# A change to a kernel

A Trainium2 kernel in raw Bass. Each change is traced through the code before it is run; then its result is given, and at the end why.

## The inputs

From the reference program:

~~~python
D_MODEL = 1024
BATCH = 1
SEQ = 256
DEPTH = 2
N_META = 16
BLOCK = 128
PAD = BLOCK - N_META
ROPE_THETA = 10000.0
NORM_EPS = 1e-6
MASK_VALUE = -1e30
MLA_HEADS = 8
MLA_Q_LORA = 256
MLA_KV_LORA = 128
MLA_NOPE = 64
MLA_ROPE = 32
MLA_V = 64
MLA_QK = MLA_NOPE + MLA_ROPE
SB_HEADS = 8
SB_HEAD_DIM = 64
DIFF_HEADS = 4
DIFF_HEAD_DIM = 64
DIFF_V_DIM = 2 * DIFF_HEAD_DIM
N_BRANCHES = 3
MLA_OUT = MLA_HEADS * MLA_V
SB_OUT = SB_HEADS * SB_HEAD_DIM
DIFF_QK = DIFF_HEADS * 2 * DIFF_HEAD_DIM
DIFF_OUT = DIFF_HEADS * DIFF_V_DIM
BRANCH_WIDTH = MLA_OUT + SB_OUT + DIFF_OUT
D_FF = 4 * D_MODEL
IN_SIZES = (MLA_Q_LORA, MLA_KV_LORA, MLA_ROPE,
            SB_OUT, SB_OUT, SB_OUT,
            DIFF_QK, DIFF_QK, DIFF_OUT,
            N_BRANCHES * D_MODEL)
IN_COLS = sum(IN_SIZES)
GRID_W = 64
CTX_LEN = 256
N_MIXERS = 4
MIX_RET, MIX_NAT, MIX_POOL, MIX_SWA = 0, 1, 2, 3
N_RET = len(range(MIX_RET, DEPTH, N_MIXERS))
N_NAT = len(range(MIX_NAT, DEPTH, N_MIXERS))
def setup_inputs(seed=0):
    out = dict(first_inputs(seed))
    for name, value in second_inputs(seed + 1).items():
        if name != "x":
            out[name + "_2"] = value
    return out
def setup_inputs(seed=0):
    import zlib
    import numpy as np
    out = dict(_drawn_inputs(seed))
    spreads = {}
    factors = {'ln1_g': 2.728,
     'mla_cq_norm_g': 8.0,
     'mla_ckv_norm_g': 8.0,
     'mla_q_norm_g': 8.0,
     'mla_k_norm_g': 8.0,
     'diff_q_norm_g': 5.307,
     'diff_k_norm_g': 5.942,
     'diff_lambda': 3.595,
     'diff_out_norm_g': 5.27,
     'gate_b': 8.0,
     'b_mod_2': 8.0,
     'norm_g_2': 8.0,
     'ret_gn_g_2': 8.0,
     'nat_rpb_2': 64.0,
     'final_norm_g_2': 8.575}
    for name, (base, spread) in spreads.items():
        noise = np.random.default_rng([zlib.crc32(name.encode()), seed]).standard_normal(out[name].shape)
        drawn = base * np.exp(spread * noise) if base else spread * noise
        out[name] = jnp.asarray(drawn.astype(out[name].dtype))
    for name, factor in factors.items():
        out[name] = (out[name] * factor).astype(out[name].dtype)
    return out
~~~

## The kernel

This version passes the check below. Parts that the changes do not touch are left out, as marked.

~~~python
from contextlib import ExitStack, contextmanager
import math
import numpy as np
import concourse.bass as bass
from concourse import mybir
F32 = mybir.dt.float32
F32R = mybir.dt.float32r
ACT = mybir.ActivationFunctionType
ALU = mybir.AluOpType
AX = mybir.AxisListType.X
P = 128
D = 1024
NC = D // P
NX, NM, NCTX = 256, 16, 256
T1 = NX + NM
T2 = NX + NCTX
# ... lines 17 to 28 left out
RAW, AHEAD, BANKS = 4, 3, 4
# ... lines 30 to 61 left out
    at = (0,) + cuts + (n,)
# ... lines 63 to 68 left out
class Count:
    def __init__(self):
        self.static, self.reg, self.per, self.entry = 0, None, 0, 0
    def add(self, n=1):
        self.static += n
# ... lines 74 to 76 left out
    def slot(self, n, ahead=0):
        assert self.reg is None or self.per % n == 0
        return (self.static + ahead) % n
    def round(self, n):
        s = self.static // n
        return s if self.reg is None or not self.per else self.reg * (self.per // n) + s
class Lane:
# ... lines 84 to 87 left out
    def count(self, sem):
        return self.seen.setdefault(sem.name, Count())
    def take(self, sem, n=1, lag=0):
        c = self.count(sem)
        c.add(n)
        if c.reg is not None or c.static > lag:
            self.eng.wait_ge(sem, c.value(lag))
    def settle(self, sem):
        c = self.count(sem)
        if c.reg is not None or c.static:
            self.eng.wait_ge(sem, c.value())
# ... lines 99 to 111 left out
def build_program(nc, t):
    ctx = ExitStack()
    with ctx:
# ... lines 115 to 131 left out
        sq = sb("sq", 2 * T2)
        tmp = sb("tmp", 2 * T2)
# ... lines 134 to 144 left out
        def ar(name, at, floats, dt=F32):
# ... lines 146 to 192 left out
        bank_free = [sem(f"bank_evacuated{i}") for i in range(BANKS)]
# ... lines 194 to 202 left out
        part_d, part_hi, part_lo = (sem(n) for n in ("hidden_ready", "hidden_hi_ready", "hidden_lo_ready"))
# ... lines 204 to 220 left out
        n_panels = t["panels"].shape[0]
        def width1(layer):
            return NX if layer == DEPTH - 1 else T1
        def wait_tiles(lane):
            for b in range(BANKS):
                k = (lane.tile.static - b + BANKS - 1) // BANKS
                if k > 0:
                    lane.eng.wait_ge(bank_free[b], k)
# ... lines 229 to 231 left out
        def _(sp):
# ... lines 233 to 235 left out
            for s in range(2):
                sp.dma_start(raw[:, s * PW:(s + 1) * PW], t["panels"][s, :, :]).then_inc(landed[s], 16)
            sp.dma_start(con[:, C_ROW:C_N], t["con"][:, C_ROW:C_N]).then_inc(tables_in, 16)
            for s in range(2, RAW):
                sp.dma_start(raw[:, s * PW:(s + 1) * PW], t["panels"][s, :, :]).then_inc(landed[s], 16)
            trips = n_panels // RAW - 1
            with sp.Fori(0, trips) as i:
                for s in range(RAW):
                    sp.wait_ge(panel_done, i * RAW + (s + 1))
                    sp.dma_start(raw[:, s * PW:(s + 1) * PW],
                                 t["panels"][bass.ds(i * RAW + (RAW + s), 1), :, :].rearrange("a p n -> p (a n)")).then_inc(landed[s], 16)
            for s in range(n_panels % RAW):
                sp.wait_ge(panel_done, trips * RAW + s + 1)
                sp.dma_start(raw[:, s * PW:(s + 1) * PW], t["panels"][(trips + 1) * RAW + s, :, :]).then_inc(landed[s], 16)
# ... lines 250 to 254 left out
        def _(pool):
# ... lines 256 to 259 left out
            def mod_group(g, last=False):
# ... lines 261 to 268 left out
                for q in range(4):
# ... lines 270 to 275 left out
                    for k in range(2):
                        if q or k:
                            step(mprod[:, :], w[k], c[0][k], ALU.mult)
                            step(acc[0], acc[0], mprod[:, :], ALU.add)
                        else:
                            step(acc[0], w[0], c[0][0], ALU.mult)
                    for k in range(2):
                        step(w[k], w[k], c[1][k], ALU.mult)
# ... lines 284 to 316 left out
        def _(pe):
# ... lines 318 to 323 left out
            def panel():
                s = lane.panel.slot(RAW)
# ... lines 326 to 329 left out
            def new_bank():
                b, r = lane.tile.slot(BANKS), lane.tile.round(BANKS)
                if not isinstance(r, int) or r > 0:
                    pe.wait_ge(bank_free[b], r)
# ... lines 334 to 353 left out
            def tiles(n, x_hi, x_lo, T, w, first=False, mod_at=(), mod_first=False):
                if mod_first:
                    mod_group()
                for i, (_, count) in enumerate(parts(n, mod_at)):
                    if i:
                        mod_group()
                    tiles_run(count, x_hi, x_lo, T, w, first and i == 0)
            def tiles_run(n, x_hi, x_lo, T, w, first):
                if first:
# ... lines 363 to 395 left out
            def stats_first(T):
                lane.take(acc_ready, NC - 2)
                for i, c0 in enumerate(NORM_TILES[T]):
                    pe.matmul(bank(6, i, i + 1), tmp[:, c0:c0 + P], ones[:, 0:1], start=(i == 0), stop=False)
            def stats_last(T):
                lane.take(sq_ready, NC)
                for i, c0 in enumerate(NORM_TILES[T]):
                    last = pe.matmul(bank(6, i, i + 1), sq[:, T2 + c0:T2 + c0 + P], ones[:, 0:1], start=False, stop=(i == len(NORM_TILES[T]) - 1))
                last.then_inc(stat_done, 1)
                for i, c0 in enumerate(NORM_TILES[T]):
                    lane.take(diag_ready)
                    last = pe.matmul(bank(5, c0, c0 + P), ones, sq[:, i * P:(i + 1) * P], start=True, stop=True)
# ... lines 408 to 430 left out
            def low_rank_sums():
                lane.take(low_sq)
                for c in range(3):
                    z = C_ROW + 31 - c // 2
                    last = pe.matmul(bank(4, 0, T1, 0, 2), con[:, z:z + 2], sq[:, c * T1:(c + 1) * T1], start=(c == 0), stop=(c == 2))
# ... lines 436 to 458 left out
            def units():
                us = ([(qm, i, MQK, i) for i in range(MH)] + [(km, i, MQK, MH + i) for i in range(MH)]
                      + [(dfq, i, P, 16 + 2 * i) for i in range(4)] + [(dfk, i, P, 24 + 2 * i) for i in range(4)])
                for u, (tens, i, rows, r) in enumerate(us):
# ... lines 463 to 465 left out
                    pe.matmul(bank(6, 0, T1, 0, UR), con[0:rows, z + 31 - r:z + 31 - r + UR], sq[0:rows, (u % 3) * T1:(u % 3 + 1) * T1], start=(u == 0), stop=(u == len(us) - 1))
                    lane.take(u_x)
                    lane.take(u_rot, lag=2)
# ... lines 469 to 471 left out
                lane.settle(u_rot)
# ... lines 473 to 506 left out
            for layer in range(DEPTH):
                tiles(12, xhi, xlo, T1, T1, first=True, mod_first=layer > 0)
# ... lines 509 to 538 left out
                def stick_scores(hh):
                    a, p0, w0 = hh % 2, 64 * (hh % 2), hh // 2 * T1
                    if hh >= 2:
                        pe.wait_ge(arg_ready, lane.count(arg_ready).static - 1)
# ... lines 543 to 553 left out
                for hh in range(SH):
# ... lines 555 to 563 left out
                    lane.count(arg_ready).add()
# ... lines 565 to 579 left out
                lane.count(sc_used).add(MH)
# ... lines 581 to 617 left out
                residual_tiles(NC, mhi, mlo, T, T1, ready=part_lo)
                tiles(FF1, xhi, xlo, T, T1, first=True, mod_at=MOD_TILES, mod_first=True)
                residual_tiles(FF1, fhi, flo, T, T1, norm=T1 if layer < DEPTH - 1 else T2, mod_after=MOD_FF, ready=part_lo)
            def swiglu_pe(T, norm=None, mod=False, mod_after=()):
                tiles(2 * FF2, xhi, xlo, T, T2, first=True, mod_at=MOD_TILES2 if mod else (), mod_first=mod)
                residual_tiles(FF2, ghi, glo, T, T2, norm=norm, mod_after=mod_after, ready=part_lo)
            def block2():
                swiglu_pe(T2, mod=True, mod_after=MOD_FF2)
                tiles(16, xhi, xlo, T2, T2, first=True, mod_first=True)
# ... lines 627 to 638 left out
                for r in range(RH):
# ... lines 640 to 656 left out
                    for c in range(4):
# ... lines 658 to 660 left out
                        last = pe.matmul(bank(7), ones, sq[:, (c % 2) * T2:(c % 2) * T2 + T2], start=(c == 0), stop=(c == 3))
# ... lines 662 to 664 left out
                residual_tiles(16, rhi, rlo, T2, T2, mod_after=MOD_RET, ready=part_lo)
                swiglu_pe(T2, mod=True, mod_after=MOD_FF3)
                swiglu_pe(T2)
                tiles(8, xhi, xlo, NX, T2, first=True)
# ... lines 669 to 705 left out
        def _(act):
            lane = Lane(act)
            def split():
                if lane.split.reg is None and lane.split.static >= n_panels:
                    return
                s = lane.split.slot(RAW)
                act.wait_ge(landed[s], (lane.split.round(RAW) + 1) * 16)
# ... lines 713 to 720 left out
            def panels(n, body=None, extra=(), tiles_each=1, first=0):
                trips, rest = divmod(n, 4)
                if trips:
                    with lane.loop(trips, [(lane.panel, 4), (lane.split, 4), (lane.tile, 4 * tiles_each)] + [(lane.count(s), 4 * k) for s, k in extra]) as i:
                        for j in range(4):
                            next_panel()
                            if body:
                                body(i * 4 + (first + j))
                            lane.tile.add(tiles_each)
                for j in range(rest):
                    next_panel()
                    if body:
                        body(first + trips * 4 + j)
                    lane.tile.add(tiles_each)
            def col(tens, i, w, n):
                return tens[:, i * w:i * w + n] if isinstance(i, int) else tens[:, bass.ds(i * w, n)]
            def evacuated():
                act.wait_ge(bank_free[lane.tile.slot(BANKS)], lane.tile.round(BANKS) + 1)
            def squares(m, T):
                if m >= 3:
                    lane.take(acc_ready)
                act.activation(sq[:, (m % 2) * T2:(m % 2) * T2 + T] if m else tmp[:, 0:T], h[:, m * T2:m * T2 + T], ACT.Square).then_inc(sq_ready, 1)
            def root(T):
                lane.count(acc_ready).add()
# ... lines 745 to 747 left out
            def norm(T, shifts=None, mod=False, then=None):
# ... lines 749 to 753 left out
                for c in range(NC):
                    lane.take(nx_ready)
                    if shifts is None:
                        act.activation(xhi[:, c * w:c * w + T], tmp[:, (c % 2) * T2:(c % 2) * T2 + T], ACT.Copy).then_inc(nhi_ready, 1)
                    else:
                        segs = shifts(c)
                        for c0, n, sh in segs:
                            last = act.activation(xhi[:, c * w + c0:c * w + c0 + n], tmp[:, (c % 2) * T2 + c0:(c % 2) * T2 + c0 + n], ACT.Identity, bias=sh)
# ... lines 762 to 786 left out
            for layer in range(DEPTH):
# ... lines 788 to 790 left out
                panels(12)
                wait_tiles(lane)
                act.activation(sq[:, 0:3 * T1], cqkv[:, :], ACT.Square).then_inc(low_sq, 1)
                panels(4, tiles_each=0)
# ... lines 795 to 797 left out
                panels(8)
                panels(4, tiles_each=0)
                lane.tile.add(len(QT) + 1)
                wait_tiles(lane)
                for i in range(2 * MH + 3):
                    lane.take(up_done)
                    b = lane.tile.slot(BANKS)
                    if i % 2 == 0:
                        if i < MH:
                            act.activation(qm[0:MQK, i * T1:(i + 1) * T1], bank(b, 0, T1, 0, MQK), ACT.Copy).then_inc(bank_free[b], 1)
                        elif i < 2 * MH:
                            j = i - MH
                            act.activation(km[0:MNOPE, j * T1:(j + 1) * T1], bank(b, 0, T1, 0, MNOPE), ACT.Copy).then_inc(bank_free[b], 1)
                        else:
                            j = i - 2 * MH
                            n = QT[j][1]
                            act.activation(vm[0:n, j * 512:(j + 1) * 512], bank(b, 0, 512, 0, n), ACT.Copy).then_inc(bank_free[b], 1)
# ... lines 815 to 820 left out
                for u in range(-1, len(src)):
                    if u + 1 < len(src):
# ... lines 823 to 826 left out
                        act.activation(sq[0:rows, a * T1:(a + 1) * T1], tens[0:rows, i * T1:(i + 1) * T1], ACT.Square).then_inc(u_sq, 1)
# ... lines 828 to 842 left out
                def latent_hi(hh):
                    p0, c = 64 * (hh % 2), hh // 2
                    b = lane.tile.slot(BANKS)
# ... lines 846 to 859 left out
                def softplus(hh):
# ... lines 861 to 864 left out
                    for v, w_ in zip(zs, ls):
                        act.activation(w_, v, ACT.Abs).then_inc(astep, 1)
                    lane.take(astep, 2)
                    for w_ in ls:
                        act.activation(w_, w_, ACT.Exp, scale=-1.0).then_inc(astep, 1)
                    lane.take(astep, 2)
                    for w_ in ls:
                        last = act.activation(w_, w_, ACT.Ln, bias=1.0)
                    last.then_inc(ln_ready, 1)
                def gate(i):
                    next_panel()
                    b = lane.tile.slot(BANKS)
                    g = layer * PL + P_GB
                    tens, at = gate_at(i)
                    act.activation(tens[:, at:at + T], bank(b, 0, T), ACT.Identity, bias=par[:, g + i:g + i + 1]).then_inc(bank_free[b], 1)
                    lane.tile.add()
                softplus(0)
                for hh in range(SH):
                    z = (hh % 2) * 1312
                    lane.take(arg_ready)
                    act.activation(att[:, z:z + 384], att[:, z:z + 384], ACT.Exp)
                    act.activation(att[0:16, z + 384:z + 656], att[0:16, z + 384:z + 656], ACT.Exp).then_inc(stick_ready, 1)
                    if hh + 1 < SH:
                        softplus(hh + 1)
                    lane.take(o_ready)
                    p0, c, b = 64 * (hh % 2), 4 + hh // 2, lane.tile.slot(BANKS)
                    act.activation(ohi[p0:p0 + 64, c * T1:(c + 1) * T1], bank(b, 0, T1, p0, p0 + 64), ACT.Copy).then_inc(ohi_ready, 1)
                    lane.tile.add()
                    for i in range(SG):
                        gate(hh * SG + i)
                    lane.tile.add(hh in MOD_STICK)
                lane.take(lam_ps)
                act.activation(sm[:, 42:44], bank(7, 0, 2), ACT.Exp).then_inc(lam_e, 1)
                def diff_exps(hh):
                    for a in range(2):
                        exps((hh % 2) * 864 + a * 432, (hh % 2) * 2 + a)
                diff_exps(0)
                for hh in range(DH):
                    if hh + 1 < DH:
                        diff_exps(hh + 1)
                    lane.take(pt_ready)
                    act.activation(att[:, 1728:1728 + 384], bank(6, 0, 384), ACT.Copy).then_inc(ptc_ready, 1)
                    act.activation(att[0:16, 1728 + 384:1728 + 656], bank(7, 0, 272, 0, 16), ACT.Copy).then_inc(ptm_ready, 1)
                    lane.take(o_ready)
                    b = lane.tile.slot(BANKS)
                    act.activation(dsq[:, hh * T1:(hh + 1) * T1], bank(b, 0, T1), ACT.Square).then_inc(do_sq, 1)
                    act.activation(dout[:, hh * T1:(hh + 1) * T1], bank(b, 0, T1), ACT.Copy).then_inc(bank_free[b], 1)
                    lane.tile.add(1 + (hh in MOD_DIFF))
                lane.take(do_ps)
                act.activation(rs[0:DH, 0:T1], bank(4, 0, T1, 0, DH), ACT.Sqrt, bias=eps[0:DH, 0:1], scale=1.0 / P).then_inc(do_rs, 1)
                act.preload_act_table(ACT.Sigmoid)
                for hh in range(DH):
                    lane.take(do_out)
                    c = 8 + hh
                    act.activation(ohi[:, c * T1:(c + 1) * T1], dout[:, hh * T1:(hh + 1) * T1], ACT.Copy).then_inc(ohi_ready, 1)
                wait_tiles(lane)
                for mp in range(NC // 2):
                    v = gates[:, :].rearrange("p (b c n) -> p b c n", b=2, c=NC)[:, :, 2 * mp:2 * mp + 2, 0:T]
                    for br in range(2):
                        act.activation(v[:, br], v[:, br], ACT.Sigmoid)
                    for m in (2 * mp, 2 * mp + 1):
                        tens, at = gate_at(2 * NC + m)
                        last = act.activation(tens[:, at:at + T], tens[:, at:at + T], ACT.Sigmoid)
                    last.then_inc(gate_ready, 1)
                for mp in range(NC // 2):
                    for br in range(3):
                        next_panel()
                        lane.tile.add(2)
                    for j in range(2):
# ... lines 934 to 939 stand in the diff
                    b = lane.tile.slot(BANKS)
                    v = tmp[:, (b % 2) * T2:(b % 2) * T2 + T]
                    act.activation(v, bank(b, 0, T), ACT.Relu).then_inc(bank_free[b], 1)
                def hidden_hi(i):
# ... lines 944 to 956 stand in the diff
                residual(FF1, T, T1 if layer < DEPTH - 1 else T2, MOD_FF)
                if layer + 1 < DEPTH:
                    load_up(layer + 1)
            def shifts(layer, j, T):
                def of(c):
                    at = layer * 2 * MODT + ((j * 3) * NC + c) * 2
                    return [(s * NX, NX, modv[:, at + s:at + s + 1]) for s in range(T // NX)]
                return of
            def swiglu(layer, j, T, norm_=None, mod=False, mod_after=()):
                norm(T, shifts(layer, j, T), mod, then=ACT.Silu)
                def pair(i):
                    next_panel()
                    b = lane.tile.slot(BANKS)
                    act.activation(tmp[:, (b // 2) * T2:(b // 2) * T2 + T], bank(b, 0, T), ACT.Silu).then_inc(bank_free[b], 1)
                    lane.tile.add()
                    next_panel()
                    evacuated()
                    lane.tile.add()
                    act.activation(col(ghi, i, T2, T), sq[:, (b // 2) * T2:(b // 2) * T2 + T], ACT.Copy).then_inc(part_hi, 1)
                for part, (at, n) in enumerate(parts(2 * FF2, MOD_TILES2 if mod else ())):
                    lane.tile.add(part > 0)
                    with lane.loop(n // 4, [(lane.panel, 4), (lane.split, 4), (lane.tile, 4)]) as i:
                        pair(i * 2 + at // 2)
                        pair(i * 2 + (at // 2 + 1))
                residual(FF2, T, norm_, mod_after)
            def block2():
                lane.take(mod2_ready)
                swiglu(0, 0, T2, None, True, MOD_FF2)
                act.dma_start(rtab[:, :], t["rtab"]).then_inc(rtab_in, 16)
                norm(T2, shifts(0, 1, T2), mod=True)
                act.activation(sm[:, 0:8], par[:, P_DEC:P_DEC + 2 * RH], ACT.Abs).then_inc(astep, 1)
                lane.take(astep)
                act.activation(sm[:, 8:16], sm[:, 0:8], ACT.Exp, scale=-1.0).then_inc(dk_e, 1)
                def qk_copy(i0):
                    def body(i):
                        b = lane.tile.slot(BANKS)
                        hd, c = divmod(i, 2)
                        act.activation(qk2[:, (hd * 4 + i0 + c) * T2:(hd * 4 + i0 + c + 1) * T2], bank(b), ACT.Copy, scale=1.0 if i0 == 0 else RQK ** -0.5).then_inc(bank_free[b], 1)
                    return body
                for i0 in (0, 2):
                    for i in range(8):
                        next_panel()
                        qk_copy(i0)(i)
                        lane.tile.add()
                for g in range(4):
                    for _ in range(3):
                        next_panel()
                    def evacuate():
                        for tt in range(4):
                            b = lane.tile.slot(BANKS)
                            if tt % 2 == 0:
                                act.activation(v2[:, tt * 2048 + g * 512:tt * 2048 + (g + 1) * 512], bank(b), ACT.Copy).then_inc(bank_free[b], 1)
                            lane.tile.add()
                    next_panel(evacuate)
                act.wait_ge(rtab_in, 16)
                def decay(r):
# ... lines 1013 to 1015 left out
                    act.activation(tmp[:, 0:512], rtab[:, R_G:R_G + 512], ACT.Exp, scale=sm[:, 36 + r:37 + r]).then_inc(r_e, 1)
                decay(0)
                for r in range(RH):
                    if r + 1 < RH:
                        decay(r + 1)
                    for c in range(4):
                        b = lane.tile.slot(BANKS)
                        lane.take(r_o)
                        act.activation(qk2[:, (r * 4 + c) * T2:(r * 4 + c + 1) * T2], bank(b), ACT.Copy).then_inc(bank_free[b], 1)
                        lane.tile.add()
                    for c in range(4):
                        lane.take(r_cen)
                        lane.take(r_var, lag=2)
                        act.activation(sq[:, (c % 2) * T2:(c % 2) * T2 + T2], qk2[:, (r * 4 + c) * T2:(r * 4 + c + 1) * T2], ACT.Square).then_inc(r_sq, 1)
# ... lines 1030 to 1034 left out
                def silu_gate(i):
                    b = lane.tile.slot(BANKS)
                    act.activation(tmp[:, (b % 2) * T2:(b % 2) * T2 + T2], bank(b), ACT.Silu).then_inc(bank_free[b], 1)
                    lane.take(part_d)
                    act.activation(col(rhi, i, T2, T2), sq[:, (b % 2) * T2:(b % 2) * T2 + T2], ACT.Copy).then_inc(part_hi, 1)
                act.preload_act_table(ACT.Silu)
                for i, (at, n) in enumerate(parts(16, MOD_TILES_G)):
                    lane.tile.add(i > 0)
                    panels(n, silu_gate, extra=((part_d, 1),), first=at)
# ... lines 1044 to 1049 left out
                def q_copy(i):
                    b = lane.tile.slot(BANKS)
                    act.activation(col(qn, i, NX, NX), bank(b, 0, NX), ACT.Copy, scale=64 ** -0.5).then_inc(bank_free[b], 1)
                panels(8, q_copy)
                def k_copy(i):
                    b = lane.tile.slot(BANKS)
                    act.activation(col(kn, i, T2, T2), bank(b), ACT.Copy).then_inc(bank_free[b], 1)
                panels(8, k_copy)
                for g in range(2):
                    for _ in range(3):
                        next_panel()
                    def evacuate():
                        for tt in range(4):
                            b = lane.tile.slot(BANKS)
                            if tt % 2 == 0:
                                act.activation(vn[:, tt * D + g * 512:tt * D + (g + 1) * 512], bank(b), ACT.Copy).then_inc(bank_free[b], 1)
# ... lines 1066 to 1101 left out
        def _(dve):
# ... lines 1103 to 1106 left out
            def split():
                if lane.split.reg is None and lane.split.static >= n_panels:
                    return
                s = lane.split.slot(RAW)
# ... lines 1111 to 1119 left out
            def panels(n, body=None, extra=(), tiles_each=1, first=0, before=None):
                def one(i):
                    next_panel(before and (lambda: before(i)))
                    if body:
                        body(i)
                    lane.tile.add(tiles_each)
                trips, rest = divmod(n, 4)
                if trips:
                    with lane.loop(trips, [(lane.panel, 4), (lane.split, 4), (lane.tile, 4 * tiles_each)] + [(lane.count(s), 4 * k) for s, k in extra]) as i:
                        for j in range(4):
                            one(i * 4 + (first + j))
                for j in range(rest):
                    one(first + trips * 4 + j)
            def col(tens, i, w, n):
                return tens[:, i * w:i * w + n] if isinstance(i, int) else tens[:, bass.ds(i * w, n)]
            def own(b):
                dve.wait_ge(bank_free[b], lane.tile.round(BANKS) + 1)
            def inverse_roots(T):
# ... lines 1138 to 1141 left out
                for i in range(n):
                    dve.tensor_scalar(sq[:, i * P:(i + 1) * P], con[:, C_ID:C_ID + P], sm[:, 52 + i:53 + i], None, ALU.mult).then_inc(diag_ready, 1)
                lane.take(rs_spread)
            def norm(T, gains, w, shifts=None, mod=False):
                mod_tile = mod and take_mod_tile()
                inverse_roots(T)
                def low(c):
                    lane.take(nhi_ready)
                    v = tmp[:, (c % 2) * T2:(c % 2) * T2 + T]
# ... lines 1151 to 1157 left out
                for c in range(NC):
                    if c >= 2:
                        lane.take(nlo_ready)
                    for c0, n, g in gains(c):
                        last = dve.scalar_tensor_tensor(tmp[:, (c % 2) * T2 + c0:(c % 2) * T2 + c0 + n], h[:, c * T2 + c0:c * T2 + c0 + n], g, bank(5, c0, c0 + n), ALU.mult, ALU.mult)
# ... lines 1163 to 1169 left out
            def accumulate(m, T):
                lane.take(sq_ready, 2 if m == 1 else 1)
                if m > 1:
                    lane.settle(acc_ready)
                dve.tensor_tensor(tmp[:, 0:T], tmp[:, 0:T], sq[:, (m % 2) * T2:(m % 2) * T2 + T], ALU.add).then_inc(acc_ready, 1)
                lane.count(acc_ready).add()
            def take_mod_tile():
                tile = lane.count(mod_done).static, lane.tile.slot(BANKS)
                lane.count(mod_done).add()
                lane.tile.add()
                return tile
            def mod_evacuate(g, b):
                dve.wait_ge(mod_done, g + 1)
                bm = par[:, P_BMOD + 4 * g:P_BMOD + 4 * g + 4].unsqueeze(2).broadcast_to([P, 4, 2])
                dve.tensor_tensor(modv[:, 8 * g:8 * g + 8].rearrange("p (m s) -> p m s", s=2),
                                  bank(b, 0, 8).rearrange("p (m s) -> p m s", s=2), bm, ALU.add).then_inc(bank_free[b], 1)
            def mod_tiles():
                mod_evacuate(*take_mod_tile())
            def residual(K, T, update, norm_=None, mod_after=()):
                norm_ = T if norm_ is None else norm_
                for m, (ends, inside) in enumerate(residual_tiles_of(K)):
# ... lines 1191 to 1200 left out
                    b = lane.tile.slot(BANKS)
# ... lines 1202 to 1206 left out
                if norm_:
                    lane.count(sq_ready).add()
            def add1(m, b, T):
                dve.tensor_tensor(h[:, m * T2:m * T2 + T], h[:, m * T2:m * T2 + T], bank(b, 0, T), ALU.add).then_inc(bank_free[b], 1)
# ... lines 1211 to 1223 left out
            def copy(dst, b, scale=None, p0=0, p1=P, n=T1):
                if scale is None:
                    dve.tensor_copy(dst, bank(b, 0, n, p0, p1)).then_inc(bank_free[b], 1)
                else:
                    dve.tensor_scalar(dst, bank(b, 0, n, p0, p1), scale, None, ALU.mult).then_inc(bank_free[b], 1)
# ... lines 1229 to 1233 left out
            lane.count(sq_ready).add()
# ... lines 1235 to 1238 left out
            for layer in range(DEPTH):
# ... lines 1240 to 1242 left out
                for i in range(12):
                    next_panel()
                    b = lane.tile.slot(BANKS)
# ... lines 1246 to 1254 left out
                for v, after in ((vs, True), (vd, False)):
                    for _ in range(4):
                        next_panel()
                    for i, (c0, n) in enumerate(QT):
                        copy(v[0:n, i * 512:(i + 1) * 512], lane.tile.slot(BANKS), None, 0, n, 512)
                        lane.tile.add()
                    if after:
                        lane.take(low_rs)
                        dve.reciprocal(rs[0:2, 0:T1], rs[0:2, 0:T1]).then_inc(low_inv, 1)
                        for i in range(8):
                            next_panel()
                            dst = dfq if i < 4 else dfk
                            copy(dst[:, (i % 4) * T1:(i % 4 + 1) * T1], lane.tile.slot(BANKS))
                            lane.tile.add()
                        lane.take(low_b)
                        for c in range(3):
                            g = L + (P_CQ + c if c < 2 else P_CKV)
                            v_ = cqkv[:, c * T1:(c + 1) * T1]
                            last = dve.scalar_tensor_tensor(v_, v_, par[:, g:g + 1], bank(6 + c // 2, 0, T1), ALU.mult, ALU.mult)
# ... lines 1274 to 1277 left out
                for i in range(2 * MH + 3):
                    lane.take(up_done)
                    b = lane.tile.slot(BANKS)
# ... lines 1281 to 1293 left out
                for u, (tens, i, rows) in enumerate(src):
# ... lines 1295 to 1297 left out
                    rot = tmp[0:rows, a * T2:a * T2 + T1]
                    lane.take(u_ps)
                    dve.tensor_tensor(rot, bank(4 + a, 0, T1, 0, rows), con[0:rows, ss:ss + T1], ALU.mult).then_inc(u_rot, 1)
                    dve.tensor_tensor(x, x, con[0:rows, cc:cc + T1], ALU.mult).then_inc(dstep, 1)
# ... lines 1302 to 1308 left out
                for u, (tens, i, rows) in enumerate(src):
                    x = tens[0:rows, i * T1:(i + 1) * T1]
                    lane.take(u_b)
                    dve.tensor_tensor(x, x, bank(4 + u % 2, 0, T1, 0, rows), ALU.mult).then_inc(u_out, 1)
                step(dve.memset(sm[:, 12:24], 1.0))
                def latent_lo(hh):
                    p0, c = 64 * (hh % 2), hh // 2
                    b = lane.tile.slot(BANKS)
                    lane.take(ohi_ready)
                    dve.tensor_tensor(olo[p0:p0 + 64, c * T1:(c + 1) * T1], bank(b, 0, T1, p0, p0 + 64), ohi[p0:p0 + 64, c * T1:(c + 1) * T1].bitcast(F32), ALU.subtract).then_inc(bank_free[b], 1)
# ... lines 1319 to 1321 left out
                def latent_probs(hh):
                    a = hh % 3
                    softmax_scales(a)
                    for i, (c0, n, rows) in enumerate(TILES3):
                        v = att[0:rows, a * 432 + c0:a * 432 + c0 + n]
                        last = dve.tensor_scalar(v, v, sm[0:rows, 24 + 3 * a + i:25 + 3 * a + i], None, ALU.mult)
# ... lines 1328 to 1343 left out
                def stick_in(hh):
# ... lines 1345 to 1349 left out
                    for c0, n, rows in ((0, 384, P), (384, 272, 16)):
                        w_ = att[0:rows, z + 656 + c0:z + 656 + c0 + n]
                        last = dve.scalar_tensor_tensor(w_, att[0:rows, z + c0:z + c0 + n], 0.0, w_, ALU.max, ALU.add)
                    last.then_inc(soft_ready, 1)
                stick_in(0)
                for hh in range(SH):
# ... lines 1356 to 1362 left out
                    p0, c, b = 64 * a, 4 + hh // 2, lane.tile.slot(BANKS)
                    dve.tensor_tensor(olo[p0:p0 + 64, c * T1:(c + 1) * T1], bank(b, 0, T1, p0, p0 + 64), ohi[p0:p0 + 64, c * T1:(c + 1) * T1].bitcast(F32), ALU.subtract).then_inc(bank_free[b], 1)
# ... lines 1365 to 1373 left out
                dve.tensor_tensor(sm[0:64, 40:42], lam2[:, :, 0:1].rearrange("p a b -> p (a b)"), lam2[:, :, 1:2].rearrange("p a b -> p (a b)"), ALU.mult).then_inc(lam_prod, 1)
# ... lines 1375 to 1380 left out
                for hh in range(DH):
                    if hh + 1 < DH:
                        if hh:
                            dve.wait_ge(pt_ready, lane.count(pt_ready).static + hh)
# ... lines 1385 to 1387 left out
                    step(dve.tensor_scalar(sm[:, 27 + 3 * a:30 + 3 * a], sm[:, 27 + 3 * a:30 + 3 * a], sm[:, 44:45], None, ALU.mult))
                    for i, (c0, n, rows) in enumerate(TILES3):
                        v = att[0:rows, at + 432 + c0:at + 432 + c0 + n]
                        last = dve.tensor_scalar(v, v, sm[0:rows, 27 + 3 * a + i:28 + 3 * a + i], None, ALU.mult)
                    step(last)
                    for i, (c0, n, rows) in enumerate(TILES3):
                        v, w_ = att[0:rows, at + c0:at + c0 + n], att[0:rows, at + 432 + c0:at + 432 + c0 + n]
                        last = dve.scalar_tensor_tensor(v, v, sm[0:rows, 24 + 3 * a + i:25 + 3 * a + i], w_, ALU.mult, ALU.subtract)
                    last.then_inc(p_ready, 1)
                    lane.tile.add()
                    if hh in MOD_DIFF:
                        mod_tiles()
                lane.count(pt_ready).add(DH)
                step(dve.tensor_scalar(sm[:, 45:46], par[:, L + P_DO:L + P_DO + 1], 1.0 - lam_init, None, ALU.mult))
                wait_tiles(lane)
                lane.take(do_rs)
                dve.reciprocal(rs[0:DH, 0:T1], rs[0:DH, 0:T1]).then_inc(do_inv, 1)
                for hh in range(DH):
                    v = dout[:, hh * T1:(hh + 1) * T1]
                    lane.take(do_b)
                    dve.scalar_tensor_tensor(v, v, sm[:, 45:46], bank(4 + hh, 0, T1), ALU.mult, ALU.mult).then_inc(do_out, 1)
                for hh in range(DH):
                    c = 8 + hh
                    v = dout[:, hh * T1:(hh + 1) * T1]
                    lane.take(ohi_ready)
                    dve.tensor_tensor(olo[:, c * T1:(c + 1) * T1], v, ohi[:, c * T1:(c + 1) * T1].bitcast(F32), ALU.subtract).then_inc(olo_ready, 1)
                T = width1(layer)
                wait_tiles(lane)
                def merged_lo(mp):
                    for j in range(2):
                        m, at = 2 * mp + j, (mp % 2 * 2 + j) * T1
                        lane.take(part_hi)
                        dve.tensor_tensor(mlo[:, m * T1:m * T1 + T], mrg[:, at:at + T], mhi[:, m * T1:m * T1 + T].bitcast(F32), ALU.subtract).then_inc(part_lo, 1)
                    lane.count(part_lo).add(2)
                for mp in range(NC // 2):
                    lane.take(gate_ready)
                    for br in range(3):
                        def products():
                            for j in range(2):
                                tens, at = gate_at(br * NC + 2 * mp + j)
                                b, gate = lane.tile.slot(BANKS, j), tens[:, at:at + T]
                                dst = gate if br else mrg[:, (mp % 2 * 2 + j) * T1:(mp % 2 * 2 + j) * T1 + T]
                                dve.tensor_tensor(dst, gate, bank(b, 0, T), ALU.mult).then_inc(bank_free[b], 1)
                        if br == 0:
                            lane.settle(part_lo)
                        next_panel(products)
                        lane.tile.add(2)
                        wait_tiles(lane)
                        if br:
                            for j in range(2):
                                tens, at = gate_at(br * NC + 2 * mp + j)
                                dst = mrg[:, (mp % 2 * 2 + j) * T1:(mp % 2 * 2 + j) * T1 + T]
                                ins = dve.tensor_tensor(dst, dst, tens[:, at:at + T], ALU.add)
                                if br == 1:
                                    step(ins)
                                else:
                                    ins.then_inc(part_d, 1)
                        elif mp:
                            merged_lo(mp - 1)
                merged_lo(NC // 2 - 1)
# ... lines 1448 to 1473 stand in the diff
                wait_tiles(lane)
            def mod_at(layer, j, kind):
                return layer * 2 * MODT + (j * 3 + kind) * NC * 2
            def gains2(layer, j, T):
                at = (layer * 3 + j) * NC * 2
                return lambda c: [(s * NX, NX, gsc[:, at + 2 * c + s:at + 2 * c + s + 1]) for s in range(T // NX)]
            def shifts(layer, j, T):
                at = mod_at(layer, j, 0)
                return lambda c: [(s * NX, NX, modv[:, at + 2 * c + s:at + 2 * c + s + 1]) for s in range(T // NX)]
            def add2(layer, j):
                at = mod_at(layer, j, 2)
                def update(m, b, T):
                    for s in range(T // NX):
                        x = h[:, m * T2 + s * NX:m * T2 + (s + 1) * NX]
                        last = dve.scalar_tensor_tensor(x, bank(b, s * NX, (s + 1) * NX), modv[:, at + 2 * m + s:at + 2 * m + s + 1], x, ALU.mult, ALU.add)
                    last.then_inc(bank_free[b], 1)
                return update
            def swiglu(layer, j, T, norm_=None, mod=False, mod_after=()):
                norm(T, gains2(layer, j, T), T2, shifts(layer, j, T), mod)
                def pair(i):
                    next_panel()
                    a = lane.tile.slot(BANKS)
                    v, w_ = tmp[:, (a // 2) * T2:(a // 2) * T2 + T], sq[:, (a // 2) * T2:(a // 2) * T2 + T]
                    own(a)
                    lane.tile.add()
                    b = lane.tile.slot(BANKS)
                    def gated():
                        lane.settle(part_lo)
                        dve.tensor_tensor(w_, v, bank(b, 0, T), ALU.mult).then_inc(bank_free[b], 1)
                    next_panel(gated)
                    own(b)
                    lane.tile.add()
                    lane.take(part_hi)
                    dve.tensor_tensor(col(glo, i, T2, T), w_, col(ghi, i, T2, T).bitcast(F32), ALU.subtract).then_inc(part_lo, 1)
                    lane.count(part_lo).add()
                for part, (at, n) in enumerate(parts(2 * FF2, MOD_TILES2 if mod else ())):
                    if part:
                        mod_tiles()
                    with lane.loop(n // 4, [(lane.panel, 4), (lane.split, 4), (lane.tile, 4), (lane.count(part_hi), 2), (lane.count(part_lo), 2)]) as i:
                        pair(i * 2 + at // 2)
                        pair(i * 2 + (at // 2 + 1))
                lane.settle(part_lo)
                residual(FF2, T, add2(layer, j), norm_, mod_after)
                wait_tiles(lane)
            def block2():
                def modulations(layer):
                    for j in range(3):
                        at = (layer * 3 + j) * NC
                        sc, ga = mod_at(layer, j, 1), mod_at(layer, j, 2)
                        g3 = par[:, P_NG + at:P_NG + at + NC].unsqueeze(2).broadcast_to([P, NC, 2])
                        dst = gsc[:, 2 * at:2 * at + 2 * NC].rearrange("p (c s) -> p c s", s=2)
                        last = dve.scalar_tensor_tensor(dst, modv[:, sc:sc + 2 * NC].rearrange("p (c s) -> p c s", s=2), 1.0, g3, ALU.add, ALU.mult)
                        if j != 1:
                            last = dve.tensor_scalar(modv[:, ga:ga + 2 * NC], modv[:, ga:ga + 2 * NC], 0.5, None, ALU.mult)
                    last.then_inc(mod2_ready, 1)
                    lane.take(mod2_ready)
# ... lines 1530 to 1537 left out
                step(dve.tensor_tensor(sm[:, 8:16], sm[:, 8:16], sm[:, 16:24], ALU.mult))
                step(dve.tensor_tensor(sm[:, 16:24], sm[:, 8:16], sm[:, 8:16], ALU.mult))
                step(dve.memset(sm[:, 24:32], 1.0 / 17))
                for k in (15, 13, 11, 9, 7, 5, 3, 1):
                    step(dve.tensor_tensor(sm[:, 24:32], sm[:, 24:32], sm[:, 16:24], ALU.mult))
                    step(dve.tensor_scalar(sm[:, 24:32], sm[:, 24:32], 1.0 / k, None, ALU.add))
                step(dve.tensor_tensor(sm[:, 24:32], sm[:, 24:32], sm[:, 8:16], ALU.mult))
                step(dve.tensor_scalar(sm[:, 32:40], dc, 0.0, None, ALU.min))
                step(dve.scalar_tensor_tensor(sm[:, 32:40], sm[:, 24:32], -2.0, sm[:, 32:40], ALU.mult, ALU.add))
# ... lines 1547 to 1550 left out
                for g in range(4):
                    for _ in range(3):
                        next_panel()
                    def evacuate():
                        for tt in range(4):
                            b = lane.tile.slot(BANKS)
# ... lines 1557 to 1566 left out
                    t1, t2_ = two(tmp[:, 0:512]), two(tmp[:, 512:1024])
                    dve.tensor_tensor(t1, x2, si, ALU.mult).then_inc(dstep, 1)
                    dve.tensor_tensor(t2_, x1, si, ALU.mult).then_inc(dstep, 1)
                    lane.take(dstep, 2)
                    dve.tensor_tensor(x1, x1, co, ALU.mult).then_inc(dstep, 1)
                    dve.tensor_tensor(x2, x2, co, ALU.mult).then_inc(dstep, 1)
# ... lines 1573 to 1576 left out
                def decay_args(r):
                    step(dve.tensor_scalar(dec[:, 0:512], rtab[:, R_B:R_B + 512], sm[:, 36 + r:37 + r], None, ALU.mult))
                    dve.scalar_tensor_tensor(dec[:, 0:512], rtab[:, R_A:R_A + 512], sm[:, 32 + r:33 + r], dec[:, 0:512], ALU.mult, ALU.add).then_inc(r_arg, 1)
                decay_args(0)
                def decayed(r):
                    lane.take(r_e)
                    step(dve.tensor_tensor(dec[:, 512:1024], dec[:, 512:1024], tmp[:, 0:512], ALU.add))
                    lane.take(r_s)
                    for i in range(3):
                        last = dve.tensor_tensor(prb[:, i * 512:(i + 1) * 512], bank(4 + i), dec[:, (i % 2) * 512:(i % 2) * 512 + 512], ALU.mult)
# ... lines 1587 to 1591 left out
                for r in range(RH):
# ... lines 1593 to 1595 left out
                    for c in range(4):
                        dve.scalar_tensor_tensor(o_(c), bank(7), -1.0 / RV, o_(c), ALU.mult, ALU.add).then_inc(r_cen, 1)
# ... lines 1598 to 1602 left out
                    for c in range(4):
                        g = P_GN + r * 4 + c
                        last = dve.scalar_tensor_tensor(o_(c), o_(c), par[:, g:g + 1], rs[:, :], ALU.mult, ALU.mult)
                    last.then_inc(r_gn, 1)
                lane.take(r_gn, RH)
                def gated(i):
                    b = lane.tile.slot(BANKS)
                    v, w_ = tmp[:, (b % 2) * T2:(b % 2) * T2 + T2], sq[:, (b % 2) * T2:(b % 2) * T2 + T2]
                    dve.wait_ge(bank_free[b], lane.tile.round(BANKS) + 1)
                    lane.settle(part_lo)
                    dve.tensor_tensor(w_, v, col(qk2, i, T2, T2), ALU.mult).then_inc(part_d, 1)
                    lane.take(part_hi)
                    dve.tensor_tensor(col(rlo, i, T2, T2), w_, col(rhi, i, T2, T2).bitcast(F32), ALU.subtract).then_inc(part_lo, 1)
                    lane.count(part_lo).add()
                for i, (at, n) in enumerate(parts(16, MOD_TILES_G)):
                    if i:
                        mod_tiles()
                    panels(n, gated, extra=((part_hi, 1), (part_lo, 1)), first=at)
                lane.settle(part_lo)
# ... lines 1622 to 1627 left out
                panels(16)
                for g in range(2):
                    for _ in range(3):
                        next_panel()
                    def evacuate():
                        for tt in range(4):
                            b = lane.tile.slot(BANKS)
# ... lines 1635 to 1655 left out
                for u in range(2 * NH):
# ... lines 1657 to 1660 left out
                    dve.tensor_scalar(v, v, sm[:, 6 + a:7 + a], None, ALU.mult).then_inc(n_p, 1)
# ... lines 1662 to 1672 left out
                for m in range(NC):
                    x = h[:, m * T2:m * T2 + NX]
                    dve.scalar_tensor_tensor(x, x, par[:, P_FG + m:P_FG + m + 1], bank(5, 0, NX), ALU.mult, ALU.mult).then_inc(fin_ready, 1)
# ... lines 1676 to 1794 left out
def layouts(a):
# ... lines 1796 to 1799 left out
    return {
        "panels": all_panels(a),
# ... lines 1802 to 1819 left out
~~~

## The check

Each version is built for the chip and then run in the instruction-level simulator with its race detector on. The run must end, and the outputs must be finite and agree with the reference within bounds. A version can fail by a data race, a semaphore race, a deadlock, NaN or inf, wrong values, a read of memory that it has not written, or a refusal by the build. The simulator fills memory that was never written with NaN and refuses most reads of bytes that still belong to an earlier tile. The race detector takes semaphore waits and drains, with what follows from them, as order. Queue order serves between TensorE's matmuls and transposes, except in the row-tile case below; on another engine it does not order a compute instruction's write after an earlier compute instruction's read, whatever the distance. It also counts as data races, when nothing orders them, two engines on one PSUM bank and 32-partition quadrant, reads included; two matmuls from different row tiles of one tiling mode into one bank and quadrant; and two Pool instructions in which different Q7 cores both read or both write the same 16 partitions, the cores being counted from each operand's start partition. A wait on an engine's compute instruction covers its earlier compute instructions. Most reads of SBUF or PSUM bytes last written under another tensor's name are refused, padding included.

## Change 1, to the kernel above

~~~diff
--- before.py
+++ after.py
@@ -934,6 +934,7 @@
                         m = 2 * mp + j
                         lane.take(part_d)
                         act.activation(mhi[:, m * T1:m * T1 + T], mrg[:, (mp % 2 * 2 + j) * T1:(mp % 2 * 2 + j) * T1 + T], ACT.Copy).then_inc(part_hi, 1)
+                lane.count(part_lo).add(NC)
                 residual(NC, T)
                 norm(T, mod=True)
                 def relu(i):
@@ -944,13 +945,22 @@
                     b = lane.tile.slot(BANKS, -1)
                     lane.take(part_d)
                     act.activation(col(fhi, i, T1, T), sq[:, (b % 2) * T2:(b % 2) * T2 + T], ACT.Copy).then_inc(part_hi, 1)
-                def relu_and_hi(i):
+                def squared(i, lag=2):
+                    b = lane.tile.slot(BANKS)
+                    act.wait_ge(bank_free[b], lane.tile.round(BANKS) + 1)
+                    lane.take(part_lo, lag=lag)
+                    act.activation(sq[:, (b % 2) * T2:(b % 2) * T2 + T], tmp[:, (b % 2) * T2:(b % 2) * T2 + T], ACT.Square).then_inc(part_d, 1)
+                def first_hidden(i):
+                    relu(i)
+                    squared(i, 1)
+                def next_hidden(i):
                     relu(i)
                     hidden_hi(i - 1)
+                    squared(i)
                 for i, (at, n) in enumerate(parts(FF1, MOD_TILES)):
                     lane.tile.add(i > 0)
-                    panels(1, relu, first=at)
-                    panels(n - 1, relu_and_hi, extra=((part_d, 1),), first=at + 1)
+                    panels(1, first_hidden, extra=((part_lo, 1),), first=at)
+                    panels(n - 1, next_hidden, extra=((part_d, 1), (part_lo, 1)), first=at + 1)
                     hidden_hi(at + n - 1)
                 if layer == DEPTH - 1:
                     act.wait_ge(ctx_in, 16)
@@ -1448,26 +1458,19 @@
                 residual(NC, T, add1)
                 wait_tiles(lane)
                 norm(T, lambda c: [(0, T, par[:, L + P_LN2 + c:L + P_LN2 + c + 1])], T1, mod=True)
-                def squared(i):
-                    b = lane.tile.slot(BANKS)
-                    v, w_ = tmp[:, (b % 2) * T2:(b % 2) * T2 + T], sq[:, (b % 2) * T2:(b % 2) * T2 + T]
-                    dve.wait_ge(bank_free[b], lane.tile.round(BANKS) + 1)
-                    lane.settle(part_lo)
-                    dve.tensor_tensor(w_, v, v, ALU.mult).then_inc(part_d, 1)
                 def hidden_lo(i):
                     b = lane.tile.slot(BANKS, -1)
                     w_ = sq[:, (b % 2) * T2:(b % 2) * T2 + T]
                     lane.take(part_hi)
                     dve.tensor_tensor(col(flo, i, T1, T), w_, col(fhi, i, T1, T).bitcast(F32), ALU.subtract).then_inc(part_lo, 1)
                     lane.count(part_lo).add()
-                def squared_and_lo(i):
-                    squared(i)
+                def earlier_lo(i):
                     hidden_lo(i - 1)
                 for i, (at, n) in enumerate(parts(FF1, MOD_TILES)):
                     if i:
                         mod_tiles()
-                    panels(1, squared, first=at)
-                    panels(n - 1, squared_and_lo, extra=((part_hi, 1), (part_lo, 1)), first=at + 1)
+                    panels(1, first=at)
+                    panels(n - 1, earlier_lo, extra=((part_hi, 1), (part_lo, 1)), first=at + 1)
                     hidden_lo(at + n - 1)
                 lane.settle(part_lo)
                 residual(FF1, T, add1, T1 if layer < DEPTH - 1 else T2, MOD_FF)
~~~

### Trace

1. Hunks in the diff's order.
 - ACT, after the merge loop: `lane.count(part_lo).add(NC)` changes ACT's private count of `part_lo`.
 - ACT, hidden phase: a new `squared` on ACT reads `tmp` half `b % 2`, writes `sq` half `b % 2`, waits on `bank_free[b]` and `part_lo`, and increments `part_d`. `first_hidden` and `next_hidden` replace `relu` and `relu_and_hi`. `extra` gains `(part_lo, 1)`.
 - DVE: its `squared` goes, with its waits on `bank_free[b]` and `lane.settle(part_lo)`. `panels(1, first=at)` has no body, and `earlier_lo` runs only `hidden_lo(i - 1)`.

2. Does ACT's `part_lo` count match DVE's increments? In layer 0, `merged_lo` increments twice for each of four `mp`, giving 8 = NC. ACT adds 8. `hidden_lo` then increments once for each hidden tile, FF1 in all, and `squared` takes once for each. Layer 1 repeats both, so the two totals remain equal on entering each phase. Only DVE is printed as incrementing `part_lo`, and PE merely waits on it. The later increments in block2 do not matter to any printed ACT wait. The counts agree.

3. Lags, first trips, layer 0, at = 0.
 - `squared(0, 1)`: the count goes 8 to 9 and the wait is for 8. All merge parts have landed.
 - `squared(1)`: 10, waits for 8.
 - `squared(2)`: 11, waits for 9, so `hidden_lo(0)` is done. Half 0 of `sq` was last used by tile 0, which is the right one.
 - A middle trip i waits for 8 + i - 1, meaning lo(0..i-2). Tile i shares its half with tile i-2, so the value is exact.
 
 The body of `Count.value` (lines 74 to 76) is left out. The call `c.value(lag)` is the interface that `take` already has. The loop receives `(part_lo, 1)`, hence 4 per trip against four takes per trip, so the loop count does not drift.

4. What happens at a boundary of `parts(FF1, MOD_TILES)`? `lane.tile.add(i > 0)` skips the modulation tile, so tile `at` has the same parity as tile `at - 1`. A lag of 2 would leave lo(at-1) still reading. `first_hidden` passes lag 1, so the wait is for base + at, all earlier lows included. The next tile, at+1, with lag 2 again waits for base + at. Its half was last used by at-2, which is covered. `squared(i, 1)` closes the question.

5. ACT's own reads of `sq`: within a part, `hidden_hi(i-2)` reads the half that `squared(i)` then overwrites. Queue order on ACT does not serve here. DVE's `hidden_lo(i-2)` first does `lane.take(part_hi)`, which follows that copy, and `squared(i)` waits for that low's `part_lo`. The chain orders both the ACT read and the DVE read before the write.

6. Are the ACT reads after ACT writes waited for? `squared(i)` reads what `relu(i)` wrote: `relu` ends in `.then_inc(bank_free[b], 1)` and `squared` waits for `lane.tile.round(BANKS) + 1` on the same `b`, before `lane.tile.add`. The tile count moves 4 a trip, so slot and round hold in the loop. The VectorE page of the Trainium skill warns that a same-engine read-after-write is not made safe by the pipeline, and speaks of a ScalarE result too; the semaphore supplies the order here. `hidden_hi(i-1)` reads what `squared(i-1)` wrote and takes `part_d` first: in trip i that take is number i of this phase, and exactly i squares have been issued, since `squared(i)` comes after it. The tail call `hidden_hi(at + n - 1)` takes the last one, with slot -1 after `lane.tile.add`.

7. `tmp` overwritten too early? `relu(i)` writes the half read by `squared(i-2)`. Between them, `next_hidden(i-1)` ran `hidden_hi(i-2)`, whose `part_d` take covers that square. At a boundary, `relu(at)` shares a half with at-1, and the tail `hidden_hi(at-1)` took its `part_d` just before. Ordered in both cases.

8. `part_d` now has two incrementing engines. Could a wait be met by the other one's increment? The merge phase increments 8 times from DVE, and ACT takes all 8 in its `mhi` copies before the hidden phase. All of the hidden phase is ACT's, and its last take waits for the whole sum. DVE's next `part_d` increments, in layer 1, come after `lane.take(gate_ready)`, an ACT signal issued much later; the silu gate's in block2 come after `hidden_lo`'s `part_hi` waits. The two sets never overlap.

9. DVE without its removed waits. `hidden_lo(i)` reads `sq` and `fhi`. The `part_hi` wait covers `hidden_hi(i)`, which itself waited for `squared(i)`, so the `sq` data is visible. DVE no longer reads `tmp`, so its `bank_free` wait there had no other user. The bodyless `panels(1, first=at)` still runs `next_panel` and `lane.tile.add`, so the slot at -1 in `earlier_lo` names tile i-1. `mod_tiles` waits on `mod_done` and reads its own bank. The removed `settle(part_lo)` guarded DVE's write of `sq`, which is gone; the final `lane.settle(part_lo)` stays.

10. First write of `sq` by ACT, after the norm: DVE put diagonals into `sq` and PE read them. DVE does `lane.take(rs_spread)` after PE, then produces what `nx_ready` signals, and ACT takes `nx_ready`. PE's reads and DVE's earlier `accumulate` reads therefore precede `squared(0)` by that chain.

11. After the phase: `squares` on ACT writes `sq` and `tmp` again. It squares `h`, which DVE updates in `add1` after settling all lows; ACT's wait in `residual` is left out, but the need to see `add1` is unchanged, and DVE's lows precede it. ACT's own last `tmp` read was waited for in step 6.

12. Deadlock? ACT at trip i waits for lo(i-2). DVE runs that in its trip i-1, needing panel i-1 and `part_hi(i-2)`; ACT issued the latter in trip i-1, and panel i has already passed on ACT. At a boundary, lo(at-1) precedes `mod_tiles` on DVE and needs only the tail `hidden_hi(at-1)`, already issued. Splits that ACT owes for those panels were issued in its own earlier `next_panel`. No cycle appears.

13. Legality: `Square` from SBUF fp32 to SBUF fp32 on ScalarE is already used on `sq`. Value: relu(x) squared, as the product gave; the high and low parts both come from that same `sq`.

14. Weighing: no fault found. The riskiest new access is ACT's write of `sq` in `squared` over DVE's late `hidden_lo` read, closed by `lane.take(part_lo, lag=lag)` with lag 1 at part starts and 2 elsewhere. The residual risk lies in the unseen `value` and `loop` helpers. The forecast is that the version passes.

Verdict before the run: it passes the check (chance of passing: 88 in 100).

### Result

The version passed the check. It also gave the right result on a Trainium2 chip.

## Why change 1 passed

A near version failed with a data race:

~~~text
RaceCondition: Single-core race (core 0)
WRITE(sq_56) without proper synchronization with prior op READ(sq_56) which is DVE instruction #588, but this WRITE is only synchronized with DVE instructions through #587.
Prior Instruction I-20614 : DVE TensorTensor wait:S[hidden_hi_ready]>=24 out=[dt.float32r@flo_93_set+4080:[[8704, 128], [1, 272]]] in=[dt.float32@sq_56_set+512:[[1024, 128], [1, 272]], dt.float32@fhi_92_set+4080:[[8704, 128], [1, 272]]] op=AluOpType.subtract  update:S[hidden_lo_ready]++1
[cut]
~~~

From that version to this one:

~~~diff
--- before.py
+++ after.py
@@ -946,12 +946,12 @@
                     lane.take(part_d)
                     act.activation(col(fhi, i, T1, T), sq[:, (b % 2) * T2:(b % 2) * T2 + T], ACT.Copy).then_inc(part_hi, 1)
-                def squared(i):
+                def squared(i, lag=2):
                     b = lane.tile.slot(BANKS)
                     act.wait_ge(bank_free[b], lane.tile.round(BANKS) + 1)
-                    lane.take(part_lo, lag=2)
+                    lane.take(part_lo, lag=lag)
                     act.activation(sq[:, (b % 2) * T2:(b % 2) * T2 + T], tmp[:, (b % 2) * T2:(b % 2) * T2 + T], ACT.Square).then_inc(part_d, 1)
                 def first_hidden(i):
                     relu(i)
-                    squared(i)
+                    squared(i, 1)
                 def next_hidden(i):
                     relu(i)
~~~

The fragile place is ACT's new write of `sq` at the start of each later part. Within a part the half `b % 2` alternates, so tile i reuses the half of tile i-2, and lag 2 waits for that tile's `hidden_lo`. At a boundary `lane.tile.add(i > 0)` skips the modulation tile's slot, so tile `at` takes the half of tile `at - 1`, whose `hidden_lo` may still be reading. `squared(i, 1)` makes `first_hidden` wait for that last increment of `part_lo`.

The near version's message shows this. The unordered read writes `flo_93_set+4080`, and 4080 = 15 × 272, so it is the low part of hidden tile 15. It reads `sq_56_set+512`, half 1, and waits for `hidden_hi_ready` at 24 = 8 + 16. The message does not name the writer; it is likely `squared(16)` opening a part, as `MOD_TILES` is not printed. With lag 2 that square waits for `part_lo` at 8 + 17 - 2 = 23, which covers lows 0 to 14. With lag 1 it waits for 24, which includes tile 15.

The rule is the check's: a compute instruction's write must be ordered after an earlier compute instruction's read by a wait or an explicit drain, with what follows from them. The old DVE code had `lane.settle(part_lo)`, which waited for every low. The changed version also gave the right result on the chip.

The trace in hindsight. The forecast was right. Step 4 decided it: it asked what the skipped tile does to the parity, found that lag 2 would leave the low of tile `at - 1` reading, and closed on `squared(i, 1)`. The near run bears that out.



The recounts hold: 8 merge increments, waits for 8, 8 and 9 in the first three trips, and 8 + `at` at a boundary. Steps 3 and 14 relied on the left-out `Count.value` and loop helper, step 11 on the left-out wait in `residual`, step 12 on the left-out body of `next_panel`, and step 10 on unseen increments of `nx_ready`. The pass settles those doubts for the simulated run.

To carry over. When a full wait on a counted semaphore becomes a lagged one over a double buffer, check the lag where a skipped slot makes two successive tiles share a half, as at the part boundaries here.
